# A change to a kernel

A Trainium2 kernel in raw Bass. Each change is traced through the code before it is run; then its result is given, and at the end why.

## The inputs

From the reference program:

~~~python
D_MODEL = 1024
BATCH = 1
SEQ = 512
DEPTH = 2
N_MIXERS = 2
N_GLA = (DEPTH + 1) // 2
N_POOL = DEPTH // 2
EPS = 1e-6
D_FF = 2816
GLA_HEADS = 4
GLA_KD = D_MODEL // 2
GLA_VD = D_MODEL
GLA_DK = GLA_KD // GLA_HEADS
GLA_DV = GLA_VD // GLA_HEADS
GATE_RANK = 16
GATE_TAU = 16.0
CHUNK = 64
POOL_WINDOWS = (2, 4, 8, 16)
POOL_GROUPS = len(POOL_WINDOWS)
POOL_GC = D_MODEL // POOL_GROUPS
MEM_LEN = 256
X_HEADS = 4
X_DH = D_MODEL // X_HEADS
kernel_name = "hybrid_gla_pool_macaron_memxattn"
_drawn_inputs = setup_inputs
def setup_inputs(seed: int = 0) -> dict:
    key = jax.random.key(seed)
    ks = iter(jax.random.split(key, 40))
    def nrm(shape, fan_in):
        return jax.random.normal(next(ks), shape, jnp.float32) * (fan_in ** -0.5)
    def gain(shape):
        return 1.0 + 0.02 * jax.random.normal(next(ks), shape, jnp.float32)
    def small(shape):
        return 0.01 * jax.random.normal(next(ks), shape, jnp.float32)
    D = D_MODEL
    return {
        "x": jax.random.normal(next(ks), (BATCH, SEQ, D), jnp.float32),
        "mem": jax.random.normal(next(ks), (BATCH, MEM_LEN, D), jnp.float32),
        "n_ffn1": gain((DEPTH, D)),
        "ffn1_w_gu": nrm((DEPTH, D, 2 * D_FF), D),
        "ffn1_w_down": nrm((DEPTH, D_FF, D), D_FF),
        "n_mix": gain((DEPTH, D)),
        "gla_w_in": nrm((N_GLA, D, 2 * GLA_KD + 2 * GLA_VD), D),
        "gla_w_g1": nrm((N_GLA, D, GATE_RANK), D),
        "gla_w_g2": nrm((N_GLA, GATE_RANK, GLA_KD), GATE_RANK),
        "gla_b_g": small((N_GLA, GLA_KD)),
        "gla_onorm": gain((N_GLA, GLA_DV)),
        "gla_w_out": nrm((N_GLA, GLA_VD, D), GLA_VD),
        "pool_w": nrm((N_POOL, POOL_GROUPS, POOL_GC, POOL_GC), POOL_GC),
        "pool_b": small((N_POOL, POOL_GROUPS, POOL_GC)),
        "pool_scale": gain((N_POOL, D)),
        "n_xattn": gain((DEPTH, D)),
        "n_mem": gain((DEPTH, D)),
        "x_w_q": nrm((DEPTH, D, D), D),
        "x_w_kv": nrm((DEPTH, D, 2 * D), D),
        "x_w_o": nrm((DEPTH, D, D), D),
        "n_ffn2": gain((DEPTH, D)),
        "ffn2_w_gu": nrm((DEPTH, D, 2 * D_FF), D),
        "ffn2_w_down": nrm((DEPTH, D_FF, D), D_FF),
        "n_final": gain((D,)),
    }
def setup_inputs(seed=0):
    import zlib
    import numpy as np
    out = dict(_drawn_inputs(seed))
    spreads = {}
    factors = {'n_ffn1': 4.032,
     'gla_b_g': 8.0,
     'gla_onorm': 5.109,
     'pool_b': 8.0,
     'pool_scale': 19.359,
     'n_xattn': 8.0,
     'n_mem': 8.0,
     'n_ffn2': 6.351,
     'n_final': 8.442}
    for name, (base, spread) in spreads.items():
        noise = np.random.default_rng([zlib.crc32(name.encode()), seed]).standard_normal(out[name].shape)
        drawn = base * np.exp(spread * noise) if base else spread * noise
        out[name] = __import__('jax').numpy.asarray(drawn.astype(out[name].dtype))
    for name, factor in factors.items():
        out[name] = (out[name] * factor).astype(out[name].dtype)
    return out
~~~

## The kernel

This version passes the check below. Parts that the changes do not touch are left out, as marked.

~~~python
from collections import namedtuple
from contextlib import ExitStack
import concourse.bass as bass
from concourse import mybir
F32 = mybir.dt.float32
F32R = mybir.dt.float32r
I32 = mybir.dt.int32
ALU = mybir.AluOpType
ACT = mybir.ActivationFunctionType
AX_X = mybir.AxisListType.X
P = 128
KB = 1024
def trunk(nc, io, out):
    _, SEQ, D = io.x.shape
    MEM = io.mem.shape[1]
    D_FF = io.ffn1_w_down.shape[1]
    T = SEQ // P
    C = D // P
    FC = D_FF // P
    HEADS = 4
    DK = D // 2 // HEADS
    DV = D // HEADS
    RANK = io.gla_w_g1.shape[2]
    TAU = 16.0
# ... lines 25 to 34 left out
    FEEDS = (0, 3, 4, 7)
    HALF = FC // 2
    HALF_GROUPS = ((0, 6), (6, 5))
    KH, TH = C // 2, SEQ // 2
    PLAIN_FIRST = (4, 2, 2, 2)
    PRODUCTS = 7
    P1, P5, P6, P4, P2, P7, P3 = range(PRODUCTS)
# ... lines 42 to 44 left out
    X_SUM_OF = {P5: 0, P6: 1, P7: 2, P3: 3}
    LEADING = (P1, P5, P6, P2)
    at, slot_end, slot_rows, area, loaded, mixed_slots, mixed_first = {}, [], [], [], [], [], {}
# ... lines 48 to 63 left out
    def place_ffn(n):
        for part in range(2):
            for s in range(part * HALF, (part + 1) * HALF):
                if s < PLAIN_FIRST[n]:
                    place(("gu", n, s), 2, 2, C, loads=1 if n == 0 and s < 2 else 2)
                else:
                    first = (PLAIN_FIRST[n], HALF)[part]
# ... lines 71 to 146 left out
    def first_of_run(m):
        return m in mixed_first.values()
    def last_of_run(m):
        return m + 1 in mixed_first.values() or m + 1 == len(mixed_slots)
# ... lines 151 to 153 left out
    with ctx:
        def sb(name, shape, dt=F32):
            return ctx.enter_context(nc.sbuf_tensor(name, shape, dt))
        def sem(name):
            return ctx.enter_context(nc.semaphore(name))
        x = sb("x", [P, C, SEQ])
        with ExitStack() as early:
            xg_blocks = early.enter_context(nc.sbuf_tensor("xg_blocks", [P, C // 2, SEQ], F32))
# ... lines 162 to 168 stand in the diff
        mem_scratch = nc.dram_tensor("mem_scratch", [D, MEM], F32).ap()
        BY_BLOCKS = ((0, 0), (0, 1), (0, 2), (0, 3), (1, 0), (1, 1))
        p_scratch = nc.dram_tensor("p_scratch", [len(BY_BLOCKS), T, MEM, P], F32).ap()
        rms_scratch = nc.dram_tensor("rms_scratch", [T, P], F32).ap()
        raw = sb("raw", [P, 2, C, COLS])
        w_hi, w_lo = sb("w_hi", [P, 2, C, COLS], F32R), sb("w_lo", [P, 2, C, COLS], F32R)
        rms = sb("rms", [P, SEQ])
# ... lines 176 to 180 left out
        sq = sb("sq", [P, 2, SEQ])
# ... lines 182 to 206 left out
        def region(name, offset, shape, dt=F32):
            with ExitStack() as e:
                if offset:
                    e.enter_context(nc.sbuf_tensor(f"below_{name}", [P, offset // 4], F32))
                return e.enter_context(nc.sbuf_tensor(name, shape, dt))
        x_tok = region("x_tok", 0, [P, T, D])
        vec_rows = region("vec_rows", 88 * KB, [P, P])
# ... lines 214 to 220 stand in the diff
        x_sums = region("x_sums", 40 * KB, [P, 4, TH])
        half_hi, half_lo = region("half_hi", 44 * KB, [P, HALF, SEQ], F32R), region("half_lo", 66 * KB, [P, HALF, SEQ], F32R)
# ... lines 223 to 227 left out
        S = region("S", 52 * KB, [P, 2, DV])
# ... lines 229 to 289 left out
        ps = ctx.enter_context(nc.psum_tensor("ps", [P, 8, 512], F32))
        names = """first_cols_done identity_ready consts_ready mask_ready
# ... lines 292 to 310 left out
                mixed_act_step mixed_dve_step x_half_ready t1_loaded t3_loaded t1_added t3_added"""
        sig = namedtuple("Semaphores", names)(*[sem(name) for name in names.split()])
# ... lines 313 to 315 left out
        first_w_loaded = [sig.form_lo_ready, sig.product_done, sig.mixed_act_step, sig.mixed_dve_step, sig.x_half_ready]
        first_loaded, vec_loaded, gates_loaded, stored = sig.t1_loaded, sig.t1_added, sig.t3_added, sig.t3_loaded
# ... lines 318 to 325 stand in the diff
        X_OUT = {2: ("OUT", 1, 0), 3: ("xo", 0, 0), 7: ("xo", 1, 0)}
        def x_final(f, m):
# ... lines 328 to 346 left out
        def transposed_taken(h):
            if h in TURNED:
                return sig.u_ready, 2 * (TURNED.index(h) + 1)
            return (sig.t1_taken, 2) if h == 1 else (sig.evacuated, at[f"t{h}"].out + 2)
        def wide(slot):
            return slot.rearrange("p (k b) n -> p k (b n)", b=2)
        def form(parts, w, i):
# ... lines 354 to 367 stand in the diff
            return (raw[:, w % 2, :, P:].rearrange("p (h k) n -> p h k n", h=2),
                    raw[:, w % 2, 0:KH, :].rearrange("p k (c n) -> p c k n", c=2))
        def form_source(w, i):
            if i in SUM_OF:
                m, which = mixed_slots.index(w), SUM_OF[i]
# ... lines 373 to 382 left out
        def product_count(m, i):
            if i == P4 and first_of_run(m) or m == len(mixed_slots):
                return OPENED + PRODUCTS * m
            return OPENED + PRODUCTS * m + i + int(first_of_run(m) and i < P4)
        def mixed_banks(n, part):
            o = at["down", n, part, 0, 0].out
            return ((o + 2) % 4, o % 4), (o + 1) % 4
# ... lines 390 to 393 left out
        def _(sp):
# ... lines 395 to 411 left out
            def load_by_token(part):
                down = io.ffn2_w_down[1].rearrange("(k p) n -> p k n", p=P)
                for half in range(2):
                    for g, (row, nrows) in enumerate(TOKEN_GROUPS):
                        w = at["down", 3, part, half, g].slot
                        first = part * HALF + row
# ... lines 418 to 421 left out
            def load_outer(m, both, s):
                before, sums = 16 * transfers_before(m), outer_sums[in_run[m] % 2]
# ... lines 424 to 480 left out
            for name in GLA_ORDER:
# ... lines 482 to 485 left out
                elif name[0] not in "ct":
                    first = {"Q": 0, "K": D // 2, "R": 2 * D}[name[0]]
# ... lines 488 to 690 left out
        def _(pe):
# ... lines 692 to 698 left out
            def project(name, right, nrows=C, k0=0, feed=None, n=SEQ, middle=None, new=None, within=None):
                w = at[name].slot
                pe.wait_ge(sig.w_lo_ready, w + 1)
                if feed is not None:
                    banks = [chunk_bank(at[name].out + c) for c in range(2)]
# ... lines 704 to 725 left out
            def project_wide(name, outs, half, left, tiles):
                w = at[name].slot
                pe.wait_ge(sig.w_lo_ready, w + 1)
                hi, lo = wide(w_hi[:, area[w]]), wide(w_lo[:, area[w]])
                for tt in range(tiles):
                    o = at[outs].out + tt
                    bank = chunk_bank(o) if half == 0 else o % 4
                    ts = slice(tt * P, (tt + 1) * P)
# ... lines 734 to 750 left out
            def norm(f):
# ... lines 752 to 754 left out
                if f in SUM_FEEDS:
                    pe.wait_ge(sig.acc_lo_ready, SUM_FEEDS.index(f) + 1)
# ... lines 757 to 763 left out
            def down_by_token(part):
                end = mixed_end(3, part)
                def ready(half, g):
                    pe.wait_ge(sig.w_lo_ready, at["down", 3, part, half, g].slot + 1)
                    pe.wait_ge(sig.mid_ready, FC * 3 + HALF * part + sum(TOKEN_GROUPS[g]))
                def tile_products(half, g, tt):
# ... lines 770 to 778 stand in the diff
                    for n in range(nrows):
                        kk = k0 + n
                        last = three_products(ps[:, bank, :], (half_hi[:, kk, ts], half_lo[:, kk, ts]),
                                              (hi[:, n, :], lo[:, n, :]), kk == 0, kk == HALF - 1)
# ... lines 783 to 799 left out
            def spread_rms(f):
                pe.wait_ge(sig.tok_ready, TOK_FEEDS.index(f) + 1)
# ... lines 802 to 805 left out
            def transpose_vectors():
                pe.wait_ge(vec_loaded, 16 * len(rows))
                pe.wait_ge(sig.mixed_act_step, act_step(mixed_end(0, 0) - 1, P5_TAKEN))
                nc.tensor.transpose(ps[:, 7, 0:NR], vec_rows[0:NR, :], ident[0:NR, 0:NR]).then_inc(sig.cols_done, 1)
            def transpose_in(m):
                if m in FIRST:
                    pe.wait_ge(x_loaded[FIRST.index(m)], 16)
# ... lines 813 to 865 left out
                pe.wait_ge(sig.h_ready, C)
                spread_rms(0)
# ... lines 868 to 885 stand in the diff
                m = mixed_first[n, part] + l
                banks, d = mixed_banks(n, part)
                b, before = banks[l % 2], banks[(l + 1) % 2]
                def count(per_slot, value):
                    return value if j is None else j * (2 * per_slot) + value
                def form_ready(i):
# ... lines 892 to 918 stand in the diff
            def last_block(n, part):
# ... lines 920 to 926 stand in the diff
                end = mixed_end(n, part)
# ... lines 928 to 934 stand in the diff
                            pe.wait_ge(sig.mid_ready, FC * n + HALF * part + k0 + nrows)
                            for c in range(2):
                                o = o0 + 2 * pair + c
# ... lines 938 to 944 stand in the diff
                                                          k0 + kk == 0, k0 + kk == HALF - 1)
                                last.then_inc(sig.part_done, 1)
            def ffn(n):
                hh = (h_hi, h_lo)
# ... lines 949 to 970 left out
            def gla_scores(h):
# ... lines 972 to 974 left out
                for tt in range(T):
                    ts = slice(tt * P, (tt + 1) * P)
# ... lines 977 to 984 left out
                for tt in range(T):
                    ts = slice(tt * P, (tt + 1) * P)
# ... lines 987 to 999 left out
            def gla_outputs(h):
# ... lines 1001 to 1003 left out
                for c in range(2):
                    bank = chunk_bank(at[f"c{h}"].out + c)
                    for tt in (2 * c, 2 * c + 1):
# ... lines 1007 to 1009 left out
                        if tt > 0:
                            ts = slice(tt * P, (tt + 1) * P)
# ... lines 1012 to 1028 left out
            def scores(i, h):
# ... lines 1030 to 1036 left out
                for tt in range(T):
                    ts = slice(tt * P, (tt + 1) * P)
# ... lines 1039 to 1051 left out
            def weighted_values(i, h):
                n = HEADS * i + h
                pe.wait_ge(sig.pT_lo_ready, n + 1)
                right = probs_T[h]
# ... lines 1056 to 1213 left out
        def _(act):
            def hi_part(out_ap, in_ap, **kw):
                return nc.scalar.activation(out_ap, in_ap, ACT.Copy, **kw)
            def split_hi(s, to, loaded, done, nrows, done_sem=None):
                act.wait_ge(raw_loaded[s], loaded)
                act.wait_ge(sig.part_done if done_sem is None else done_sem, done)
                hi_part(w_hi[:, to, 0:nrows, :], raw[:, s, 0:nrows, :]).then_inc(sig.w_hi_ready, 1)
# ... lines 1221 to 1227 left out
            def form_hi(m, i, done_sem, done):
                w = mixed_slots[m]
                if i == P5 and by_transfer(m):
                    act.wait_ge(sig.t1_added, T1_OPENED + 16 * (transfers_before(m) + 1))
                elif i == P7 and by_transfer(m):
                    act.wait_ge(sig.t3_added, T3_OPENED + 16 * (transfers_before(m) + 1))
                elif i in SUM_OF:
                    act.wait_ge(sig.w_sum_ready, sum_count(m, SUM_STEP[i]))
                else:
                    act.wait_ge(raw_loaded[w % 2], loaded[w])
                act.wait_ge(done_sem, done)
                hi_part(form(w_hi, w, i), form_source(w, i)).then_inc(sig.w_hi_ready if i == P3 else sig.form_hi_ready, 1)
            def scale_x(f, kk):
                n = KH * FEEDS.index(f) + kk
                act.wait_ge(*x_final(f, kk))
                if kk > 0:
                    act.wait_ge(sig.x_sum_step, OPENED + 4 * n)
                elif n > 0:
                    act.wait_ge(sig.form_lo_ready, OPENED + 6 * mixed_first[n // KH, 0])
                hi_part(x_scaled[:], x[:, kk, :], scale=gain(f, kk)).then_inc(sig.x_scaled_ready, 1)
            def x_sums_hi(f, kk):
                n = KH * FEEDS.index(f) + kk
                act.wait_ge(sig.x_sum_step, OPENED + 4 * n + 4)
                hi_part(s_hi[:, :, kk, :], x_sums[:]).then_inc(sig.x_sums_hi_ready, 1)
# ... lines 1252 to 1265 left out
                    x_sums_hi(f, 2)
                    scale_x(f, 3)
# ... lines 1268 to 1280 stand in the diff
                    hi_part(half_hi[:, s, :], t[:, s % 2, :]).then_inc(sig.mid_hi_ready, 1)
                if part == 0:
                    for s in (PLAIN_FIRST[n] - 2, PLAIN_FIRST[n] - 1):
# ... lines 1284 to 1287 left out
                        else:
                            for i in (P7, P3):
                                form_hi(m0, i, sig.part_done, before_run)
                else:
                    for i in (P7, P3):
                        form_hi(m0, i, sig.part_done, before_run)
# ... lines 1294 to 1326 stand in the diff
                    elif part == 0:
# ... lines 1328 to 1335 stand in the diff
                split_next(at["gu", 0, 0].slot)
                first_square(3)
# ... lines 1338 to 1346 left out
                for c in range(2):
                    act.wait_ge(sig.evacuated, at["gu", 0, 1].out + c + 1)
                    hi_part(half_hi[:, c, :], t[:, c, :]).then_inc(sig.mid_hi_ready, 1)
# ... lines 1350 to 1409 left out
            def first_square(tt):
# ... lines 1411 to 1415 left out
                nc.scalar.activation((t, sq)[tt % 2][:].rearrange("p a b -> p (a b)"), x_tok[:, tt, :], ACT.Square,
                                     scale=float(D) ** -0.5, accum_out=rms_tok[:, tt:tt + 1])\
# ... lines 1418 to 1438 left out
            def token_squares(half, tt):
# ... lines 1440 to 1443 left out
                nc.scalar.activation(sq[:, n % 2, :], x_by_token[:, tt, half * SEQ:(half + 1) * SEQ], ACT.Square,
                                     scale=float(D) ** -0.5, accum_out=(first_sums, last_sums)[half][:, tt:tt + 1])\
# ... lines 1446 to 1793 left out
            for tt in range(T):
# ... lines 1795 to 1798 left out
                nc.scalar.activation(x_by_token[:, tt, 0:SEQ], x_by_token[:, tt, 0:SEQ], ACT.Copy,
                                     scale=y_rms[:, tt:tt + 1]).then_inc(sig.y_out_by_act, 1)
# ... lines 1801 to 1804 left out
        def _(dve):
# ... lines 1806 to 1809 left out
            def split_lo(s, to, hi_count, nrows):
                dve.wait_ge(sig.w_hi_ready, hi_count)
                lo_part(w_lo[:, to, 0:nrows, :], raw[:, s, 0:nrows, :], w_hi[:, to, 0:nrows, :])\
                    .then_inc(sig.w_lo_ready, 1)
# ... lines 1814 to 1820 left out
            def form_lo(m, i):
                w = mixed_slots[m]
                dve.wait_ge(*form_hi_count(m + int(i == P4), i))
                lo_part(form(w_lo, w, i), form_source(w, i), form(w_hi, w, i))\
                    .then_inc(sig.w_lo_ready if i == P3 else sig.form_lo_ready, 1)
            def sum_columns(m):
                w = mixed_slots[m]
                dve.wait_ge(raw_loaded[w % 2], loaded[w])
                if by_transfer(m):
                    return
                if m > 0:
                    dve.wait_ge(*form_lo_count(m - 1, P7))
                nc.vector.tensor_tensor(outer_sums[in_run[m] % 2][:], *outer_columns(w), ALU.add)\
                  .then_inc(sig.w_sum_ready, 1)
            def sum_three(m):
                dve.wait_ge(sig.w_sum_ready, sum_count(m, 1))
                if by_transfer(m):
                    dve.wait_ge(sig.t1_added, T1_OPENED + 16 * (transfers_before(m) + 1))
                nc.vector.tensor_tensor(inner_sums[:, 0], quarter(mixed_slots[m], 1, 1), outer_sums[in_run[m] % 2][:, 0],
                                        ALU.add).then_inc(sig.w_sum_ready, 1)
            def sum_four(m):
                dve.wait_ge(sig.w_sum_ready, sum_count(m, 2))
                if m > 0:
                    dve.wait_ge(sig.form_lo_ready, form_count(m, P4))
                for n in range(4):
                    if m == mixed_first[n, 0]:
                        dve.wait_ge(sig.x_sum_step, OPENED + 16 * (n + 1))
                nc.vector.tensor_tensor(inner_sums[:, 1], quarter(mixed_slots[m], 1, 0), inner_sums[:, 0], ALU.add)\
                  .then_inc(sig.w_sum_ready, 1)
            def sum_x(f, kk):
                step = 4 * (KH * FEEDS.index(f) + kk)
                low, high = slice(0, TH), slice(TH, SEQ)
                dve.wait_ge(sig.x_scaled_ready, OPENED + step // 4 + 1)
                if step > 0:
                    dve.wait_ge(sig.x_sums_ready, OPENED + step // 4)
                nc.vector.scalar_tensor_tensor(x_sums[:, 0, :], x[:, kk + KH, high], gain(f, kk + KH), x_scaled[:, high],
                                               ALU.mult, ALU.subtract).then_inc(sig.x_sum_step, 1)
                nc.vector.tensor_tensor(x_sums[:, 2, :], x_scaled[:, low], x_scaled[:, high], ALU.subtract)\
                  .then_inc(sig.x_sum_step, 1)
                dve.wait_ge(sig.x_sum_step, OPENED + step + 1)
                nc.vector.scalar_tensor_tensor(x_sums[:, 1, :], x_sums[:, 0, :], -1.0, x_scaled[:, low],
                                               ALU.mult, ALU.subtract).then_inc(sig.x_sum_step, 1)
                dve.wait_ge(sig.x_sum_step, OPENED + step + 3)
                nc.vector.scalar_tensor_tensor(x_sums[:, 3, :], x[:, kk + KH, low], gain(f, kk + KH), x_sums[:, 1, :],
                                               ALU.mult, ALU.add).then_inc(sig.x_sum_step, 1)
            def x_sums_lo(f, kk):
                n = KH * FEEDS.index(f) + kk
                dve.wait_ge(sig.x_sums_hi_ready, OPENED + n + 1)
                dve.wait_ge(sig.x_sum_step, OPENED + 4 * n + 4)
                lo_part(s_lo[:, :, kk, :], x_sums[:], s_hi[:, :, kk, :]).then_inc(sig.x_sums_ready, 1)
            def feed_last_pairs(f, pair, split_after, residual):
# ... lines 1872 to 1879 left out
                else:
# ... lines 1881 to 1885 left out
                    first = mixed_slots.index(split_after + 3)
# ... lines 1887 to 1889 left out
                    sum_three(first)
                    x_sums_lo(f, 2)
                    sum_x(f, 3)
                    sum_four(first)
            def mixed_run(n, part):
                m0, end = mixed_first[n, part], mixed_end(n, part)
                banks, d = mixed_banks(n, part)
                turning = (n, part) == (3, 0)
# ... lines 1898 to 1933 stand in the diff
                    lo_part(half_lo[:, s % HALF, :], t[:, s % 2, :], half_hi[:, s % HALF, :]).then_inc(sig.mid_ready, 1)
                def plain_gate(s):
                    dve.wait_ge(sig.part_done, at["gu", n, s].part + 1)
                    nc.vector.tensor_tensor(t[:, s % 2, :], ps[:, at["gu", n, s].out % 4, :], rms[:], ALU.mult)\
                      .then_inc(sig.evacuated, 1)
                def plain_gated(s):
                    dve.wait_ge(sig.part_done, at["gu", n, s].part + 2)
                    dve.wait_ge(sig.silu_done, FC * n + s + 1)
                    nc.vector.tensor_tensor(t[:, s % 2, :], t[:, s % 2, :], ps[:, (at["gu", n, s].out + 1) % 4, :],
                                            ALU.mult).then_inc(sig.evacuated, 1)
                if part == 0:
# ... lines 1945 to 1954 left out
                    form_lo(m0, P7)
                    form_lo(m0, P3)
                else:
                    for i in (P7, P3):
                        form_lo(m0, i)
                for l in range(end - m0):
# ... lines 1961 to 2007 stand in the diff
            def window_counts():
                nc.vector.memset(inv_count[:, 0, :], 1.0).then_inc(sig.counts_ready, 1)
                dve.wait_ge(sig.counts_ready, 1)
                nc.vector.tensor_tensor_scan(inv_count[:, 3, :], inv_count[:, 0, :], inv_count[:, 0, :], 0.0, ALU.mult,
                                             ALU.add).then_inc(sig.counts_ready, 1)
# ... lines 2013 to 2018 left out
            def opening():
# ... lines 2020 to 2036 left out
                for c in range(2):
                    dve.wait_ge(sig.mid_hi_ready, c + 1)
                    lo_part(half_lo[:, c, :], t[:, c, :], half_hi[:, c, :]).then_inc(sig.mid_ready, 1)
# ... lines 2040 to 2046 left out
                dve.wait_ge(sig.mid_ready, 2)
# ... lines 2048 to 2140 left out
            def turn_block(m):
                dve.wait_ge(*x_final(7, m))
                if m >= 4:
                    dve.wait_ge((sig.x_stored_even, sig.x_stored_odd)[m // 2 % 2], 2 * 2 * 4 * 16)
                nc.vector.transpose(x_blocks[:, m % 4, :], x[:, m, :]).then_inc(sig.x_blocks_ready, 1)
# ... lines 2146 to 2687 left out
def kernel(**inputs):
# ... lines 2689 to 2693 left out
    for name, value in inputs.items():
        array = np.ascontiguousarray(value)
        arrays[f"in_{name}"] = array
        io[name] = nc.dram_tensor(f"in_{name}", array.shape, mybir.dt.from_np(array.dtype), kind="ExternalInput").ap()
# ... lines 2698 to 2702 left out
~~~

## The check

Each version is built for the chip and then run in the instruction-level simulator with its race detector on. The run must end, and the outputs must be finite and agree with the reference within bounds. A version can fail by a data race, a semaphore race, a deadlock, NaN or inf, wrong values, a read of memory that it has not written, or a refusal by the build. The simulator fills memory that was never written with NaN and refuses most reads of bytes that still belong to an earlier tile.

## Change 1, to the kernel above

~~~diff
--- before.py
+++ after.py
@@ -162,7 +162,8 @@
             mem_tok = early.enter_context(nc.sbuf_tensor("mem_tok", [P, MT, D], F32))
             x_turned = early.enter_context(nc.sbuf_tensor("x_turned", [P, T, SEQ], F32))
             mem_blocks = early.enter_context(nc.sbuf_tensor("mem_blocks", [P, MT, D], F32))
-        h_hi, h_lo = sb("h_hi", [P, C, SEQ], F32R), sb("h_lo", [P, C, SEQ], F32R)
+        h_both = sb("h_both", [P, 2, C, SEQ], F32R)
+        h_hi, h_lo = h_both[:, 0], h_both[:, 1]
         TURNED = (0, 2)
         o_scratch = nc.dram_tensor("o_scratch", [len(TURNED), T, DV, P], F32).ap()
         x_scratch = nc.dram_tensor("x_scratch", [SEQ, D], F32).ap()
@@ -214,7 +215,8 @@
         first_rows = region("first_rows", 89 * KB, [P, P])
         mid_hi = region("mid_hi", 0, [P, FC, SEQ], F32R)
         mid_lo = region("mid_lo", 44 * KB, [P, FC, SEQ], F32R)
-        s_hi, s_lo = region("s_hi", 0, [P, 4, KH, TH], F32R), region("s_lo", 16 * KB, [P, 4, KH, TH], F32R)
+        s_both = region("s_both", 0, [P, 2, 4, KH, TH], F32R)
+        s_hi, s_lo = s_both[:, 0], s_both[:, 1]
         outer_sums = (region("outer_even", 32 * KB, [P, 2, KH, P]), region("outer_odd", 40 * KB, [P, 2, KH, P]))
         inner_sums = region("inner_sums", 36 * KB, [P, 2, KH, P])
         x_scaled = region("x_scaled", 38 * KB, [P, SEQ])
@@ -318,8 +320,14 @@
         OPENED = 16
         T1_OPENED, T3_OPENED = 16 * len(rows), 112
         OUTER_LOADED = 16 * transfers_before(len(mixed_slots))
-        U4_SEEDED, C11_TAKEN, C22_READY, C12_TAKEN, C21_TAKEN, GATED = range(6)
-        SEEDED, P5_TAKEN, LOW_SILU = 1, 2, 3
+        DVE_ORDER = (UP_SUM, LOW_GATED, U4_SEEDED, HIGH_SUM, HIGH_RMS, LOW_SUM, LOW_RMS, HIGH_GATED, UP_PART,
+                     UP_READY) = tuple(range(10))
+        DVE_FIRST = (U4_SEEDED, LOW_SUM, LOW_RMS, UP_PART, UP_READY)
+        DVE_LAST = (UP_SUM, HIGH_SUM, LOW_GATED, HIGH_RMS, HIGH_GATED)
+        ACT_ORDER = (UP_RIGHT, SEEDED, P5_TAKEN, RIGHT_SEEDED, HIGH_RIGHT, LOW_RIGHT, LOW_SILU) = tuple(range(7))
+        ACT_FIRST = (SEEDED, P5_TAKEN, RIGHT_SEEDED, LOW_RIGHT, LOW_SILU)
+        ACT_LAST = (UP_RIGHT, HIGH_RIGHT)
+        DVE_STEPS, ACT_STEPS = len(DVE_ORDER), len(ACT_ORDER)
         block = ctx.enter_context(nc.Block())
         FEED_AFTER = (1, 4, 5)
         X_COUNTED = (1, 4, 5, 6)
@@ -354,14 +362,18 @@
             spot = (SPOT[i] + 4 * area[w]) % 8
             flat = parts[:].rearrange("p s k n -> p (s k n)")[:, spot * KH * P:(spot + 1) * KH * P]
             return flat.rearrange("p (k n) -> p k n", n=P)
+        def step_count(order, first, last, m, step):
+            if step in first:
+                if first_of_run(m):
+                    return OPENED + len(order) * m + first.index(step) + 1
+                return OPENED + len(order) * m - len(last) + step + 1
+            if last_of_run(m):
+                return OPENED + len(order) * m + len(first) + last.index(step) + 1
+            return OPENED + len(order) * m + len(first) + step + 1
         def dve_step(m, step):
-            if step == U4_SEEDED:
-                return OPENED + 6 * m + (1 if first_of_run(m) else -1)
-            if step in (C21_TAKEN, GATED):
-                return OPENED + 6 * m + (5, 6)[step - C21_TAKEN] + (0 if last_of_run(m) else 1)
-            return OPENED + 6 * m + {C11_TAKEN: 2, C22_READY: 3, C12_TAKEN: 4}[step]
+            return step_count(DVE_ORDER, DVE_FIRST, DVE_LAST, m, step)
         def act_step(m, step):
-            return OPENED + 3 * m + step
+            return step_count(ACT_ORDER, ACT_FIRST, ACT_LAST, m, step)
         def quarter(w, row, col):
             return raw[:, w % 2, row * KH:(row + 1) * KH, col * P:(col + 1) * P]
         def outer_columns(w):
@@ -770,9 +782,9 @@
                     o, ts = at["down", 3, part, half, LAST_GROUP].out + tt, slice(tt * P, (tt + 1) * P)
                     bank = chunk_bank(o) if g == 0 else o % 4
                     if (half, g, tt) == (0, 0, 1):
-                        pe.wait_ge(sig.mixed_dve_step, dve_step(end - 1, C12_TAKEN))
+                        pe.wait_ge(sig.mixed_dve_step, dve_step(end - 1, UP_SUM))
                     if (half, g, tt) == (0, 0, 2):
-                        pe.wait_ge(sig.mixed_dve_step, dve_step(end - 1, C21_TAKEN))
+                        pe.wait_ge(sig.mixed_dve_step, dve_step(end - 1, HIGH_SUM))
                     s = area[at["down", 3, part, half, g].slot]
                     hi, lo = wide(w_hi[:, s]), wide(w_lo[:, s])
                     k0, nrows = TOKEN_GROUPS[g]
@@ -868,18 +880,22 @@
             def activation_form(i, kk):
                 low, high = slice(0, TH), slice(TH, SEQ)
                 if i in X_SUM_OF:
-                    return s_hi[:, X_SUM_OF[i], kk, :], s_lo[:, X_SUM_OF[i], kk, :]
+                    return s_both[:, :, X_SUM_OF[i], kk, :]
                 k, ts = {P1: (kk, low), P2: (kk + KH, low), P4: (kk + KH, high)}[i]
-                return h_hi[:, k, ts], h_lo[:, k, ts]
+                return h_both[:, :, k, ts]
             def block_product(n, m, i, bank):
                 w = mixed_slots[min(m, len(mixed_slots) - 1)] if i != P4 else mixed_slots[m - 1]
                 hi, lo = form(w_hi, w, i), form(w_lo, w, i)
                 for kk in range(KH):
-                    right_hi, right_lo = activation_form(i, kk)
+                    right = activation_form(i, kk)
                     to, fresh = ps[:, bank, 0:TH], i in (P1, P5) and kk == 0
-                    nc.tensor.matmul(to, hi[:, kk, :], right_hi, start=fresh, stop=False, skip_group_check=True)
-                    nc.tensor.matmul(to, hi[:, kk, :], right_lo, start=False, stop=False, skip_group_check=True)
-                    last = nc.tensor.matmul(to, lo[:, kk, :], right_hi, start=False, stop=kk == KH - 1,
+                    if i == P5:
+                        nc.tensor.matmul(to, hi[:, kk, :], right[:, 0, :], start=fresh, stop=False, skip_group_check=True)
+                        nc.tensor.matmul(to, hi[:, kk, :], right[:, 1, :], start=False, stop=False, skip_group_check=True)
+                    else:
+                        nc.tensor.matmul(ps[:, bank, :], hi[:, kk, :], right, start=fresh, stop=False,
+                                         skip_group_check=True)
+                    last = nc.tensor.matmul(to, lo[:, kk, :], right[:, 0, :], start=False, stop=kk == KH - 1,
                                             skip_group_check=True)
                 last.then_inc(sig.product_done, 1)
             def mixed_slot(n, part, l, j=None):
@@ -892,27 +908,28 @@
                     pe.wait_ge(sig.form_lo_ready, count(6, form_count(m, i)))
                 form_ready(P1)
                 if m > 0:
-                    pe.wait_ge(sig.mixed_dve_step, count(6, dve_step(m - 1, C11_TAKEN)))
+                    pe.wait_ge(sig.mixed_dve_step, count(DVE_STEPS, dve_step(m - 1, LOW_SUM)))
                 block_product(n, m, P1, 6)
                 form_ready(P5)
                 if m > 0:
-                    pe.wait_ge(sig.mixed_act_step, count(3, act_step(m - 1, P5_TAKEN)))
+                    pe.wait_ge(sig.mixed_act_step, count(ACT_STEPS, act_step(m - 1, P5_TAKEN)))
                 if (part, l) == (0, 0):
                     pe.wait_ge(sig.x_sums_ready, OPENED + KH * (n + 1))
                 if (n, part, l) == (0, 1, 0):
                     pe.wait_ge(sig.cols_ready, 2)
                 block_product(n, m, P5, 7)
                 form_ready(P6)
-                pe.wait_ge(sig.mixed_act_step, count(3, act_step(m, SEEDED)))
+                pe.wait_ge(sig.mixed_act_step, count(ACT_STEPS, act_step(m, SEEDED)))
                 block_product(n, m, P6, b)
                 if l > 0:
                     form_ready(P4)
-                    pe.wait_ge(sig.mixed_dve_step, count(6, dve_step(m - 1, C22_READY)))
+                    pe.wait_ge(sig.mixed_dve_step, count(DVE_STEPS, dve_step(m - 1, UP_READY)))
                     block_product(n, m, P4, before)
                 form_ready(P2)
                 block_product(n, m, P2, 6)
                 form_ready(P7)
-                pe.wait_ge(sig.mixed_dve_step, count(6, dve_step(m, U4_SEEDED)))
+                pe.wait_ge(sig.mixed_dve_step, count(DVE_STEPS, dve_step(m, U4_SEEDED)))
+                pe.wait_ge(sig.mixed_act_step, count(ACT_STEPS, act_step(m, RIGHT_SEEDED)))
                 block_product(n, m, P7, b)
                 pe.wait_ge(sig.w_lo_ready, count(1, mixed_slots[m] + 1))
                 block_product(n, m, P3, d)
@@ -920,7 +937,7 @@
                 end = mixed_end(n, part)
                 banks, _ = mixed_banks(n, part)
                 pe.wait_ge(sig.form_lo_ready, form_count(end, P4))
-                pe.wait_ge(sig.mixed_dve_step, dve_step(end - 1, C22_READY))
+                pe.wait_ge(sig.mixed_dve_step, dve_step(end - 1, UP_READY))
                 block_product(n, end, P4, banks[(end - 1 - mixed_first[n, part]) % 2])
             def half_down(n, part):
                 w0, o0 = at["down", n, part, 0, 0].slot, at["down", n, part, 0, 0].out
@@ -928,7 +945,7 @@
                 with pe.Fori(0, 2) as i:
                     for pair in range(2):
                         if pair == 1:
-                            pe.wait_ge(sig.mixed_dve_step, dve_step(end - 1, C21_TAKEN))
+                            pe.wait_ge(sig.mixed_dve_step, dve_step(end - 1, HIGH_SUM))
                         for g, (k0, nrows) in enumerate(HALF_GROUPS):
                             s = 2 * pair + g
                             pe.wait_ge(sig.w_lo_ready, w0 + s + 1 + 4 * i)
@@ -938,7 +955,7 @@
                                 if g == 0:
                                     pe.wait_ge(sig.evacuated, o - 3 + 4 * i)
                                 if (pair, g, c) == (0, 0, 1):
-                                    pe.wait_ge(sig.mixed_dve_step, dve_step(end - 1, C12_TAKEN))
+                                    pe.wait_ge(sig.mixed_dve_step, dve_step(end - 1, UP_SUM))
                                 for kk in range(nrows):
                                     last = three_products(ps[:, o % 4, :], weights(area[w0 + s], kk, c),
                                                           (half_hi[:, k0 + kk, :], half_lo[:, k0 + kk, :]),
@@ -1268,13 +1285,26 @@
             def mixed_run(n, part):
                 m0, end = mixed_first[n, part], mixed_end(n, part)
                 before_run = slot_end[mixed_slots[m0] - 1]
-                banks, _ = mixed_banks(n, part)
+                banks, d = mixed_banks(n, part)
                 o = at["down", n, part, 0, 0].out
+                def low_right(m, s):
+                    act.wait_ge(sig.product_done, product_count(m, P2))
+                    act.wait_ge(sig.mid_ready, FC * n + s - 1)
+                    if n != 3 and m == mixed_first[n, 1]:
+                        act.wait_ge(sig.x_half_ready, OPENED + C * (n + 1))
+                    hi_part(t[:, s % 2, 0:TH], ps[:, 6, TH:]).then_inc(sig.mixed_act_step, 1)
+                def high_right(m, s, b):
+                    act.wait_ge(sig.product_done, product_count(m + 1, P4) if m + 1 < end else OPENED + PRODUCTS * end)
+                    hi_part(t[:, s % 2, TH:], ps[:, b, TH:]).then_inc(sig.mixed_act_step, 1)
+                def up_right(m, s):
+                    act.wait_ge(sig.product_done, product_count(m, P3))
+                    act.wait_ge(sig.mixed_dve_step, dve_step(m, UP_READY))
+                    hi_part(sq[:, s % 2, TH:], ps[:, d, TH:]).then_inc(sig.mixed_act_step, 1)
                 def high_silu(m, s):
-                    act.wait_ge(sig.mixed_dve_step, dve_step(m, C21_TAKEN))
+                    act.wait_ge(sig.mixed_dve_step, dve_step(m, HIGH_RMS))
                     nc.scalar.activation(t[:, s % 2, TH:], t[:, s % 2, TH:], ACT.Silu).then_inc(sig.silu_done, 1)
                 def half_mid_hi(m, s):
-                    act.wait_ge(sig.mixed_dve_step, dve_step(m, GATED))
+                    act.wait_ge(sig.mixed_dve_step, dve_step(m, HIGH_GATED))
                     hi_part(half_hi[:, s % HALF, :], t[:, s % 2, :]).then_inc(sig.mid_hi_ready, 1)
                 def plain_mid_hi(s):
                     act.wait_ge(sig.evacuated, at["gu", n, s].out + 2)
@@ -1294,33 +1324,42 @@
                 for l in range(end - m0):
                     m, s = m0 + l, l + (PLAIN_FIRST[n], HALF)[part]
                     following, w = m + 1 < end, mixed_slots[m] + 1
+                    if l > 0:
+                        up_right(m - 1, s - 1)
+                        form_hi(m, P3, sig.product_done, product_count(m - 1, P3))
                     act.wait_ge(sig.product_done, product_count(m, P1))
                     if l == 0:
                         act.wait_ge(sig.evacuated, o - 1)
                     if l >= 2:
-                        act.wait_ge(sig.mixed_dve_step, dve_step(m - 2, C21_TAKEN))
-                    nc.scalar.activation(ps[:, banks[l % 2], 0:TH], ps[:, 6, 0:TH], ACT.Copy).then_inc(sig.mixed_act_step, 1)
-                    if l > 0:
-                        form_hi(m, P3, sig.product_done, product_count(m - 1, P3))
+                        act.wait_ge(sig.mixed_dve_step, dve_step(m - 2, HIGH_SUM))
+                    nc.scalar.activation(ps[:, banks[l % 2], :], ps[:, 6, :], ACT.Copy).then_inc(sig.mixed_act_step, 1)
                     if following:
                         form_hi(m + 1, P1, sig.product_done, product_count(m, P1))
                     act.wait_ge(sig.product_done, product_count(m, P5))
                     if l >= 2:
-                        act.wait_ge(sig.mixed_dve_step, dve_step(m - 2, C22_READY))
+                        act.wait_ge(sig.mixed_dve_step, dve_step(m - 2, LOW_GATED))
                     hi_part(sq[:, s % 2, TH:], ps[:, 7, 0:TH]).then_inc(sig.mixed_act_step, 1)
                     if following:
                         for i in (P5, P6):
                             form_hi(m + 1, i, sig.product_done, product_count(m, i))
+                    act.wait_ge(sig.product_done, product_count(m, P6))
+                    if l > 0:
+                        act.wait_ge(sig.mixed_dve_step, dve_step(m - 1, UP_SUM))
+                    nc.scalar.activation(ps[:, d, TH:], ps[:, banks[l % 2], TH:], ACT.Copy, scale=-1.0)\
+                      .then_inc(sig.mixed_act_step, 1)
                     if not following:
                         split_hi(w % 2, area[w], loaded[w], product_count(m, P6), slot_rows[w], sig.product_done)
                     if l == 0:
                         form_hi(m, P4, sig.part_done, before_run)
                     else:
+                        high_right(m - 1, s - 1, banks[(l + 1) % 2])
                         form_hi(m, P4, sig.product_done, product_count(m, P4))
+                    low_right(m, s)
+                    if l > 0:
                         high_silu(m - 1, s - 1)
                     if following:
                         form_hi(m + 1, P2, sig.product_done, product_count(m, P2))
-                    act.wait_ge(sig.mixed_dve_step, dve_step(m, C11_TAKEN))
+                    act.wait_ge(sig.mixed_dve_step, dve_step(m, LOW_RMS))
                     nc.scalar.activation(t[:, s % 2, 0:TH], t[:, s % 2, 0:TH], ACT.Silu).then_inc(sig.mixed_act_step, 1)
                     if l > 0:
                         half_mid_hi(m - 1, s - 1)
@@ -1328,8 +1367,10 @@
                         plain_mid_hi(s - 1)
                     if following:
                         form_hi(m + 1, P7, sig.product_done, product_count(m, P7))
+                up_right(m, s)
                 split_hi((w + 1) % 2, area[w + 1], loaded[w + 1], product_count(m, P3), slot_rows[w + 1],
                          sig.product_done)
+                high_right(m, s, banks[(end - m0 - 1) % 2])
                 high_silu(m, s)
                 half_mid_hi(m, s)
             def opening():
@@ -1898,36 +1939,49 @@
                 def seed_fourth(m, s, b):
                     dve.wait_ge(sig.product_done, product_count(m, P6))
                     dve.wait_ge(sig.mixed_act_step, act_step(m, P5_TAKEN))
-                    if m > 0:
-                        dve.wait_ge(sig.mixed_dve_step, dve_step(m - 1, C12_TAKEN))
+                    if m > m0:
+                        dve.wait_ge(sig.mixed_dve_step, dve_step(m - 1, UP_SUM))
                     nc.vector.scalar_tensor_tensor(ps[:, d, 0:TH], ps[:, b, 0:TH], -1.0, sq[:, s % 2, TH:], ALU.mult,
                                                    ALU.subtract).then_inc(sig.mixed_dve_step, 1)
-                def low_gate(m, s):
-                    dve.wait_ge(sig.product_done, product_count(m, P2))
-                    dve.wait_ge(sig.mid_ready, FC * n + s - 1)
-                    if n != 3 and m == mixed_first[n, 1]:
-                        dve.wait_ge(sig.x_half_ready, OPENED + C * (n + 1))
-                    nc.vector.tensor_tensor(t[:, s % 2, 0:TH], ps[:, 6, 0:TH], rms[:, 0:TH], ALU.mult)\
+                def up_sum(m, s):
+                    dve.wait_ge(sig.mixed_act_step, act_step(m, UP_RIGHT))
+                    nc.vector.tensor_tensor(sq[:, s % 2, TH:], sq[:, s % 2, TH:], ps[:, d, 0:TH], ALU.add)\
                       .then_inc(sig.mixed_dve_step, 1)
-                def high_up(m, s, b):
-                    dve.wait_ge(sig.product_done, product_count(m, P7))
-                    if m >= 2:
-                        dve.wait_ge(sig.mixed_dve_step, dve_step(m - 2, GATED))
-                    nc.vector.scalar_tensor_tensor(sq[:, s % 2, 0:TH], ps[:, b, 0:TH], -1.0, sq[:, s % 2, TH:], ALU.mult,
-                                                   ALU.subtract).then_inc(sig.mixed_dve_step, 1)
                 def low_gated(m, s):
-                    dve.wait_ge(sig.product_done, product_count(m, P3))
                     dve.wait_ge(sig.mixed_act_step, act_step(m, LOW_SILU))
-                    nc.vector.tensor_tensor(t[:, s % 2, 0:TH], t[:, s % 2, 0:TH], ps[:, d, 0:TH], ALU.mult)\
+                    dve.wait_ge(sig.mixed_dve_step, dve_step(m, UP_SUM))
+                    nc.vector.tensor_tensor(t[:, s % 2, 0:TH], t[:, s % 2, 0:TH], sq[:, s % 2, TH:], ALU.mult)\
                       .then_inc(sig.mixed_dve_step, 1)
-                def high_gate(m, s, b):
-                    dve.wait_ge(sig.product_done, product_count(m + 1, P4) if m + 1 < end else OPENED + PRODUCTS * end)
-                    nc.vector.tensor_tensor(t[:, s % 2, TH:], ps[:, b, 0:TH], rms[:, TH:], ALU.mult)\
+                def high_sum(m, s, b):
+                    dve.wait_ge(sig.mixed_act_step, act_step(m, HIGH_RIGHT))
+                    nc.vector.tensor_tensor(t[:, s % 2, TH:], t[:, s % 2, TH:], ps[:, b, 0:TH], ALU.add)\
+                      .then_inc(sig.mixed_dve_step, 1)
+                def high_rms(m, s):
+                    dve.wait_ge(sig.mixed_dve_step, dve_step(m, HIGH_SUM))
+                    nc.vector.tensor_tensor(t[:, s % 2, TH:], t[:, s % 2, TH:], rms[:, TH:], ALU.mult)\
+                      .then_inc(sig.mixed_dve_step, 1)
+                def low_sum(m, s):
+                    dve.wait_ge(sig.mixed_act_step, act_step(m, LOW_RIGHT))
+                    nc.vector.tensor_tensor(t[:, s % 2, 0:TH], t[:, s % 2, 0:TH], ps[:, 6, 0:TH], ALU.add)\
+                      .then_inc(sig.mixed_dve_step, 1)
+                def low_rms(m, s):
+                    dve.wait_ge(sig.mixed_dve_step, dve_step(m, LOW_SUM))
+                    nc.vector.tensor_tensor(t[:, s % 2, 0:TH], t[:, s % 2, 0:TH], rms[:, 0:TH], ALU.mult)\
                       .then_inc(sig.mixed_dve_step, 1)
                 def high_gated(m, s):
                     dve.wait_ge(sig.silu_done, FC * n + s + 1)
-                    dve.wait_ge(sig.mixed_dve_step, dve_step(m, C22_READY))
+                    dve.wait_ge(sig.mixed_dve_step, dve_step(m, UP_READY))
                     nc.vector.tensor_tensor(t[:, s % 2, TH:], t[:, s % 2, TH:], sq[:, s % 2, 0:TH], ALU.mult)\
+                      .then_inc(sig.mixed_dve_step, 1)
+                def up_part(m, s, b):
+                    dve.wait_ge(sig.product_done, product_count(m, P7))
+                    if m >= 2:
+                        dve.wait_ge(sig.mixed_dve_step, dve_step(m - 2, HIGH_GATED))
+                    nc.vector.scalar_tensor_tensor(sq[:, s % 2, 0:TH], ps[:, b, 0:TH], -1.0, sq[:, s % 2, TH:], ALU.mult,
+                                                   ALU.subtract).then_inc(sig.mixed_dve_step, 1)
+                def up_ready(m, s, b):
+                    dve.wait_ge(sig.mixed_dve_step, dve_step(m, UP_PART))
+                    nc.vector.tensor_tensor(sq[:, s % 2, 0:TH], sq[:, s % 2, 0:TH], ps[:, b, TH:], ALU.subtract)\
                       .then_inc(sig.mixed_dve_step, 1)
                 def half_mid_lo(s):
                     dve.wait_ge(sig.mid_hi_ready, FC * n + s + 1)
@@ -1961,47 +2015,61 @@
                     m, s = m0 + l, l + (PLAIN_FIRST[n], HALF)[part]
                     b, before = banks[l % 2], banks[(l + 1) % 2]
                     following, w = m + 1 < end, mixed_slots[m] + 1
-                    if l > 0:
-                        low_gated(m - 1, s - 1)
-                        form_lo(m, P3)
-                    if following:
+                    if l == 0:
                         sum_columns(m + 1)
-                        if l == 0:
-                            seed_fourth(m, s, b)
+                        seed_fourth(m, s, b)
                         form_lo(m + 1, P1)
                         sum_three(m + 1)
                         form_lo(m + 1, P5)
-                        if l == 0:
-                            low_gate(m, s)
-                    if l > 0:
-                        seed_fourth(m, s, b)
+                        low_sum(m, s)
+                        form_lo(m + 1, P6)
+                        low_rms(m, s)
+                        form_lo(m, P4)
+                        sum_four(m + 1)
+                        up_part(m, s, b)
+                        form_lo(m + 1, P2)
+                        up_ready(m, s, b)
+                        if part == 0:
+                            half_mid_lo(s - 1)
+                        form_lo(m + 1, P7)
+                        if turning:
+                            turn_block(l)
+                        continue
+                    up_sum(m - 1, s - 1)
+                    form_lo(m, P3)
+                    low_gated(m - 1, s - 1)
+                    if following:
+                        sum_columns(m + 1)
+                        form_lo(m + 1, P1)
+                        sum_three(m + 1)
+                        form_lo(m + 1, P5)
+                    seed_fourth(m, s, b)
                     if following:
                         form_lo(m + 1, P6)
                     else:
                         split_lo(w % 2, area[w], w + 1, slot_rows[w])
-                    if l > 0:
-                        high_gate(m - 1, s - 1, before)
+                    high_sum(m - 1, s - 1, before)
                     form_lo(m, P4)
-                    if l > 0:
-                        high_gated(m - 1, s - 1)
+                    high_rms(m - 1, s - 1)
+                    low_sum(m, s)
                     if following:
                         sum_four(m + 1)
-                    if l > 0:
-                        low_gate(m, s)
+                    low_rms(m, s)
+                    high_gated(m - 1, s - 1)
                     if following:
                         form_lo(m + 1, P2)
-                        if l > 0 or part == 0:
-                            half_mid_lo(s - 1)
-                        high_up(m, s, b)
+                    up_part(m, s, b)
+                    half_mid_lo(s - 1)
+                    up_ready(m, s, b)
+                    if following:
                         form_lo(m + 1, P7)
                         if turning:
                             turn_block(l)
-                    else:
-                        high_up(m, s, b)
-                        half_mid_lo(s - 1)
+                up_sum(m, s)
+                split_lo((w + 1) % 2, area[w + 1], w + 2, slot_rows[w + 1])
+                high_sum(m, s, b)
                 low_gated(m, s)
-                high_gate(m, s, b)
-                split_lo((w + 1) % 2, area[w + 1], w + 2, slot_rows[w + 1])
+                high_rms(m, s)
                 high_gated(m, s)
                 half_mid_lo(s)
                 dve.wait_ge(sig.mid_ready, FC * n + s + 1)
~~~

### Trace

1. The hunks in order.
   - `h_both` [P,2,C,SEQ] and `s_both` [P,2,4,KH,TH] replace hi/lo pairs of the same total bytes.
   - New step tables: 10 DVE steps and 7 ACT steps per slot, with `step_count`.
   - `down_by_token` waits are renamed to `UP_SUM` and `HIGH_SUM`.
   - `block_product` (all but P5) multiplies hi by [hi|lo] into a full 512-column bank.
   - `mixed_slot`, `last_block` and `half_down` get renamed waits, and P7 gains a wait on `RIGHT_SEEDED`.
   - ACT gains `up_right`, `RIGHT_SEEDED`, `high_right` and `low_right`, and `SEEDED` now copies a whole bank.
   - DVE gains `up_sum`, `high_sum`, `high_rms`, `low_sum`, `low_rms`, `up_part` and `up_ready`, in a new order.

2. Operands. `right` is [P,2,256], with 4096 elements between hi and lo in both tensors, which fits a 16-bit step. There are 512 moving columns and 512 fp32 outputs, so one bank. `s_both` is 32 KiB from 0, and `outer_even` starts at 32 KB, so nothing new overlaps. The output is written as [P,512] against [P,2,256]: element counts agree, and no printed line shows a stricter builder test.

3. Algebra. The left half holds hi·hi + lo·hi and the right half hi·lo.
   - Bank 6 gathers P1+P2 in both halves; `low_right` plus `low_sum` adds them.
   - Bank b is seeded with all of bank 6, then P6, P7 and P4 add to it.
   - d left is −b left − P5. d right is −b right through `scale=-1.0`. P3 adds to both.
   - `up_part` gives −b left − P5, and `up_ready` subtracts b right.
   - P5 stays whole in bank 7 left.
   Every total matches the former formula, so values close.

4. Are written-bits set for right halves that only ACT seeds? Bank 6 gets `start=fresh` over 512 columns on P1. For b and d, the down products write `ps[:, o % 4, :]` in full. The body of `project` that writes the plain gate/up banks is left out; its default is `n=SEQ`, 512. Four outputs of two plain slots cover all four banks. No fault shows.

5. DVE counts. A first slot m0 issues U4, LOW_SUM, LOW_RMS, UP_PART, UP_READY: values 10·m0+1 to +5 above OPENED. A middle trip issues `up_sum, low_gated, seed_fourth, high_sum, high_rms, low_sum, low_rms, high_gated, up_part, up_ready`, which is `DVE_ORDER` exactly, from 10m−5. The tail is `up_sum, high_sum, low_gated, high_rms, high_gated`, which is `DVE_LAST`. ACT likewise: five, then seven per trip from 7m−2, then `up_right`, `high_right`. Counts agree.

6. The `j` form multiplies 2·10 and 2·7. LOW_SUM of a first slot is 10m+2, against 10m+1 elsewhere. Could a Fori starting at l=1 carry a value one too high? The Fori bounds are left out. If so, P1 waits for LOW_RMS, which does not depend on that P1, so this stays only slower.

7. Deadlock, middle trip.
   - ACT: `up_right(m-1)` needs P3(m−1) and UP_READY(m−1), both from the trip before.
   - SEEDED needs P1(m) and HIGH_SUM(m−2); P5_TAKEN needs LOW_GATED(m−2).
   - DVE: `up_sum` needs UP_RIGHT; `form_lo(m, P3)` needs the form just made.
   - `high_right(m-1)` needs P4(m), which needs UP_READY(m−1).
   - `high_silu` needs HIGH_RMS, reached after `form_lo(m, P4)`, whose hi form ACT issues earlier.
   - In the tail, `split_hi` precedes `high_right`, matching `split_lo` before `high_sum`; `last_block` needs only UP_READY(end−1).
   No cycle appears. The producer of `x_half_ready` is left out; its wait moved from DVE to ACT with the first write of t.

8. SBUF hazards.
   - `low_right` overwrites t[s%2, 0:TH] after `mid_ready, FC * n + s - 1`, so slot s−2 is finished.
   - `high_right` follows the earlier `low_right`, whose wait covers the other half.
   - `up_right` overwrites sq[TH:] after UP_READY, which is past the reads by `seed_fourth` and `up_part`.
   - P5_TAKEN of m+2 waits for LOW_GATED(m).
   All are ordered.

9. PSUM reuse against PE. P1(m+1) clears bank 6 after LOW_SUM(m). P4 enters b after UP_READY. P7 waits for both U4_SEEDED and RIGHT_SEEDED. At l=0, `evacuated, o - 1` covers outputs o−4, o−3 and o−2, the banks of b, d and the other b. `half_down` waits for UP_SUM on d and HIGH_SUM on banks[0], where the last slot sits (l = 6, 8 or 10). PE is ordered.

10. ACT against DVE in one bank. `low_sum` follows LOW_RIGHT, `high_sum` follows HIGH_RIGHT, and `up_sum` follows UP_RIGHT. What orders `seed_fourth(m)` and RIGHT_SEEDED(m)? DVE reads `ps[:, b, 0:TH]` and writes `ps[:, d, 0:TH]` after P6(m), `act_step(m, P5_TAKEN)` and UP_SUM(m−1). ACT reads `ps[:, banks[l % 2], TH:]` and writes `ps[:, d, TH:]` after P6(m) and UP_SUM(m−1). P5_TAKEN comes before RIGHT_SEEDED on ACT, so it does not order the pair, and ACT never waits for U4_SEEDED. Neither waits for the other.

11. Can they meet in time? On a middle trip ACT makes the P5 form of m+1, then the P6 form, then RIGHT_SEEDED. DVE takes `form_lo(m+1, P5)` once the P5 form exists, then `seed_fourth`. Each has about one form's work before its access, so they can arrive together. At l=0 DVE issues `seed_fourth` before the forms, still unordered. The columns are disjoint, but the Trainium skill's PSUM page states that ScalarE and VectorE in the same bank and quadrant collide at disjoint columns too, reads against reads included. Both banks b and d are shared here over all 128 partitions. The replaced version had no ACT access to b or d alongside `seed_fourth`.

12. Weighing. Counts, values, memory and deadlock close. The one open fault is the unordered ACT/DVE pair on banks b and d, present at every mixed slot and first met in slot 0 of run (0, 0). Byte ranges do not overlap, so a purely byte-level detector would let it by; a bank-level one reports it. The forecast is a PSUM bank conflict, with real doubt.

Verdict before the run: it fails with a data race (chance of passing: 45 in 100).

### Result

The version failed with a data race.

~~~text
PsumBankConflict: PSUM bank conflict (core 0): Activation READ(ps) and the earlier DVE READ(ps) both use PSUM bank 0, partitions 0-31, and nothing orders them: the earlier instruction is DVE instruction #87 and engine Activation is only synchronized with DVE instructions through #85.
Prior Instruction I-14336 : DVE TensorScalarPtr wait:S[mixed_dve_step]>=22 out=[dt.float32@ps_set+512:[[4096, 128], [1, 256]]] in=[dt.float32@ps_set:[[4096, 128], [1, 256]], -1, dt.float32@sq_set+768:[[1024, 128], [1, 256]]] op0=AluOpType.mult reverse0=False op1=AluOpType.subtract reverse1=False apply_transpose=False is_tensor_scalar_addr=False is_scalar_tensor_tensor=True is_tensor_tensor_scan=False negate_second_output=False  update:S[mixed_dve_step]++1
Current Instruction I-9535 : ACT Activation wait:S[mixed_dve_step]>=22 out=[dt.float32@ps_set+768:[[4096, 128], [1, 256]]] in=[dt.float32@ps_set+256:[[4096, 128], [1, 256]], 0, -1, 0] func=ActivationFunctionType.Copy  update:S[mixed_act_step]++1
~~~

## Trying a fix

Step 10 found it: DVE #87 is `seed_fourth`, and the Activation is RIGHT_SEEDED of slot 1; both wait for UP_SUM(0), 16+5+0+1=22, and read bank 0. ACT must instead wait for U4_SEEDED(m), 24 here, which also covers the writes to `d`.

~~~diff
--- before.py
+++ after.py
@@ -1344,6 +1344,5 @@
                             form_hi(m + 1, i, sig.product_done, product_count(m, i))
                     act.wait_ge(sig.product_done, product_count(m, P6))
-                    if l > 0:
-                        act.wait_ge(sig.mixed_dve_step, dve_step(m - 1, UP_SUM))
+                    act.wait_ge(sig.mixed_dve_step, dve_step(m, U4_SEEDED))
                     nc.scalar.activation(ps[:, d, TH:], ps[:, banks[l % 2], TH:], ACT.Copy, scale=-1.0)\
                       .then_inc(sig.mixed_act_step, 1)
~~~

ACT now touches banks b and d only after `seed_fourth(m)`, and U4_SEEDED(m) counts past UP_SUM(m-1), so the dropped wait is covered. No count changes. The new risk is a cycle, but DVE reaches `seed_fourth` needing only P6(m), P5_TAKEN and the P1 and P5 forms of m+1, all issued earlier on ACT. Left-out loop bounds and later slots could still hide a second fault. Chance of passing: 83 in 100.

The patched version passed the check.

The run confirms that the pair was the fault, and the check met no second one behind it; the patched version was not run on a chip. The patch cures it by making RIGHT_SEEDED wait for `seed_fourth` of the same slot. The forecast's "needing only P6(m), P5_TAKEN and the P1 and P5 forms" is false: later slots also need, for instance, UP_RIGHT(m-1) and LOW_SILU(m-1), and P6(m) is PE's product. Its "ACT now touches banks b and d only after `seed_fourth(m)`" holds for RIGHT_SEEDED but not for every access: SEEDED(m) writes b and UP_RIGHT(m-1) reads d before `seed_fourth(m)`, which waits for counts past both.

## Why change 1 failed

The deciding rule is on the Trainium skill's PSUM page: ScalarE and VectorE at once in one bank and quadrant collide, even on reads at disjoint columns, and colliding accesses can give wrong data. Before the change ACT touched bank b only in SEEDED, ahead of P6, for which `seed_fourth` waits, so PE ordered the two engines. A chip would be harmed when the accesses overlap in time; not run.

The trace in hindsight. The forecast of the failure was right. Step 10 decided it, with P5_TAKEN ahead of RIGHT_SEEDED and so not ordering the pair.

Step 12's "first met in slot 0" is false: the conflict reported is in slot 1. Its "present at every mixed slot" and step 11's "still unordered" at l=0 are likely false too: in slot 0 `sum_three` follows `seed_fourth` on DVE, and ACT's P6 form, ahead of its copy, likely awaits that sum. `SUM_STEP` is left out, so this is not certain.

Step 7's "`last_block` needs only UP_READY(end−1)" is false but harmless: it also waits for `form_count(end, P4)` on `form_lo_ready`, and DVE issues that form before the tail.

Step 6 rested on left-out Fori bounds, step 4 partly on the left-out `project` body, step 11's timing on a guess. The first result settles step 12's doubt: the checker works by bank.

To carry over. When a change lets two engines use one PSUM bank and quadrant, even at disjoint columns, look for a wait of one on the other, direct or through other instructions, since earlier waits that both share do not order the pair; then check first and later trips apart, as queue order may order the pair on some of them only.
